# A change to a kernel

A Trainium2 kernel in raw Bass. Each change is traced through the code before it is run; then its result is given, and at the end why.

## The inputs

From the reference program:

~~~python
D_MODEL = 1024
BATCH = 1
SEQ = 512
DEPTH = 2
HEAD_DIM = 64
D_CONV = 512
D_LRU = 512
N_CONV_GROUPS = D_CONV // HEAD_DIM
N_LRU_HEADS = D_LRU // HEAD_DIM
D_MIX = D_CONV + D_LRU
D_IN = 3 * D_CONV + 2 * D_LRU
CONV_A_WIDTH = 3
CONV_B_WIDTH = 4
LRU_C = 8.0
D_FF = 3072
N_EXPERTS = 8
TOP_K = 2
D_FF_EXPERT = 3584
MOE_BLOCK = 128
N_DENSE = (DEPTH + 1) // 2
N_MOE = DEPTH // 2
EPS = 1e-6
kernel_name = "hymba_conv_rglru_moe_trunk"
_drawn_inputs = setup_inputs
def setup_inputs(seed: int = 0) -> dict:
    key = jax.random.key(seed)
    ks = jax.random.split(key, 24)
    f32 = jnp.float32
    def nrm(k, shape, fan_in):
        return jax.random.normal(k, shape, f32) * (fan_in ** -0.5)
    def gain(k, shape):
        return 1.0 + 0.05 * jax.random.normal(k, shape, f32)
    def small(k, shape):
        return 0.02 * jax.random.normal(k, shape, f32)
    u = jax.random.uniform(ks[10], (DEPTH, D_LRU), f32, 0.9, 0.999)
    s_root = u ** (1.0 / LRU_C)
    lam = jnp.log(s_root) - jnp.log1p(-s_root)
    return {
        "x": jax.random.normal(ks[0], (BATCH, SEQ, D_MODEL), f32),
        "norm_mix_g": gain(ks[1], (DEPTH, D_MODEL)),
        "w_in": nrm(ks[2], (DEPTH, D_MODEL, D_IN), D_MODEL),
        "conv_a_w": nrm(ks[3], (DEPTH, CONV_A_WIDTH, D_CONV), CONV_A_WIDTH),
        "conv_a_b": small(ks[4], (DEPTH, D_CONV)),
        "conv_b_w": nrm(ks[5], (DEPTH, CONV_B_WIDTH, D_LRU), CONV_B_WIDTH),
        "conv_b_b": small(ks[6], (DEPTH, D_LRU)),
        "lru_w_r": nrm(ks[7], (DEPTH, N_LRU_HEADS, HEAD_DIM, HEAD_DIM), HEAD_DIM),
        "lru_b_r": small(ks[8], (DEPTH, D_LRU)),
        "lru_w_i": nrm(ks[9], (DEPTH, N_LRU_HEADS, HEAD_DIM, HEAD_DIM), HEAD_DIM),
        "lru_b_i": small(ks[11], (DEPTH, D_LRU)),
        "lru_lambda": lam,
        "mix_out_g": gain(ks[12], (DEPTH, D_MIX)),
        "w_out": nrm(ks[13], (DEPTH, D_MIX, D_MODEL), D_MIX),
        "norm_ffn_g": gain(ks[14], (DEPTH, D_MODEL)),
        "ffn_w1": nrm(ks[15], (N_DENSE, D_MODEL, D_FF), D_MODEL),
        "ffn_w3": nrm(ks[16], (N_DENSE, D_MODEL, D_FF), D_MODEL),
        "ffn_w2": nrm(ks[17], (N_DENSE, D_FF, D_MODEL), D_FF),
        "router_w": nrm(ks[18], (N_MOE, D_MODEL, N_EXPERTS), D_MODEL),
        "expert_w1": nrm(ks[19], (N_MOE, N_EXPERTS, D_MODEL, D_FF_EXPERT), D_MODEL),
        "expert_w3": nrm(ks[20], (N_MOE, N_EXPERTS, D_MODEL, D_FF_EXPERT), D_MODEL),
        "expert_w2": nrm(ks[21], (N_MOE, N_EXPERTS, D_FF_EXPERT, D_MODEL), D_FF_EXPERT),
        "final_g": gain(ks[22], (D_MODEL,)),
    }
def setup_inputs(seed=0):
    import zlib
    import numpy as np
    out = dict(_drawn_inputs(seed))
    spreads = {}
    factors = {'lru_b_r': 4.31, 'lru_b_i': 5.647}
    for name, (base, spread) in spreads.items():
        noise = np.random.default_rng([zlib.crc32(name.encode()), seed]).standard_normal(out[name].shape)
        drawn = base * np.exp(spread * noise) if base else spread * noise
        out[name] = __import__('jax').numpy.asarray(drawn.astype(out[name].dtype))
    for name, factor in factors.items():
        out[name] = (out[name] * factor).astype(out[name].dtype)
    return out
~~~

## The kernel

This version passes the check below. Parts that the changes do not touch are left out, as marked.

~~~python
from contextlib import ExitStack
import concourse.bass as bass
from concourse import mybir
P = 128
F32 = mybir.dt.float32
F32R = mybir.dt.float32r
U32 = mybir.dt.uint32
I32 = mybir.dt.int32
ALU = mybir.AluOpType
ACT = mybir.ActivationFunctionType
AX = mybir.AxisListType.X
D = 1024
T = 512
KD = D // P
TB = T // P
LAYERS = 2
DC = 512
JT = DC // P
E = 8
EPS = 1e-6
RAW, CONV = 3, 6
UNIT = 2048
MIX_UNITS = 14
SECTIONS = (3, 4, 2, 0, 1)
OUT_ORDER = (0, 2, 3, 1)
FFN_G, MOE_G = 3072 // 256, 3584 // 256
HALF = T // 2
WIN = 192
MORE = (2 * T - 1) // WIN
DEEP = (T - 1) // WIN
VIS = E + MORE + 1
F0 = 2
FFN_BASE = MIX_UNITS
MIX1_BASE = FFN_BASE + 2 * 3 * FFN_G
MOE_BASE = MIX1_BASE + MIX_UNITS
MOE_F = F0 + 2 * 2 * FFN_G
BIG = 3.0e38
C_CAW, C_CAB, C_CBW, C_CBB, C_BR, C_BI, C_LAM, C_MG, C_END = 0, 24, 32, 64, 72, 80, 88, 96, 112
C_HBR, C_HBI, C_SP2 = 0, 8, 16
def build_program(nc, x, norm_mix_g, w_in, conv_a_w, conv_a_b, conv_b_w, conv_b_b, lru_w_r, lru_b_r,
                  lru_w_i, lru_b_i, lru_lambda, mix_out_g, w_out, norm_ffn_g, ffn_w1, ffn_w3, ffn_w2,
                  router_w, expert_w1, expert_w3, expert_w2, final_g, out):
    with ExitStack() as ctx:
        def sb(name, shape, dt):
            return ctx.enter_context(nc.sbuf_tensor(name, shape, dt))
        def sem(name):
            return ctx.enter_context(nc.semaphore(name))
        raw = sb("raw", [P, RAW, UNIT], F32)
        whi = sb("whi", [P, CONV, UNIT], F32R)
        wlo = sb("wlo", [P, CONV, UNIT], F32R)
        XN = sb("XN", [P, 2, KD, T], F32R)
        RES = sb("RES", [P, TB, D], F32)
        OV = sb("OV", [P, 8192], F32)
        hid = sb("hid", [P, 2, 2, HALF], F32R)
        ident = sb("ident", [P, P], F32)
        tri = sb("tri", [P, P], F32)
        ones = sb("ones", [P, P], F32)
# ... lines 58 to 60 left out
        RW = sb("RW", [P, KD, 2 * E], F32R)
        SM = sb("SM", [P, 64], F32)
# ... lines 63 to 65 left out
        tok = sb("tok", [P, TB], U32)
        lists = sb("lists", [P, 2, VIS], U32)
        idx = sb("idx", [P, 2], U32)
        table = sb("table", [1, 8], I32)
        PS = ctx.enter_context(nc.psum_tensor("PS", [P, 8, 512], F32))
        mhalf, eps1, tiny, warm = (small[:, i:i + 1] for i in range(4))
        Y = OV[:, 0:4096].rearrange("p (t n) -> p t n", t=KD)
# ... lines 73 to 75 left out
        BD = OV[:, 7168:8192].rearrange("p (g j n) -> p g j n", g=2, j=JT)
# ... lines 77 to 80 left out
        c1, s1, sl, c3, hm = (OV[:, 512 * i:512 * i + 512].rearrange("p (b n) -> p b n", b=2) for i in range(5))
        gath = OV[:, 2560:4608].rearrange("p (b n) -> p b n", b=2)
        yt = OV[:, 4608:6656].rearrange("p (b n) -> p b n", b=2)
        c1c = OV[:, 0:2048].rearrange("p (b n) -> p b n", b=2)
        gF = OV[:, 7168:8192]
        rt = [OV[:, 6656 + 32 * i:6688 + 32 * i] for i in range(16)]
        r3 = [v.rearrange("p (b e) -> p b e", b=TB) for v in rt]
        eio = r3[15]
        vec = rt[14]
        m1, i1, m2, i2, gd, zero8 = (vec[:, a:b] for a, b in ((0, 4), (4, 8), (8, 12), (12, 16), (16, 20), (24, 32)))
        extra, cum, cumx, cbase = (rt[12][:, 8 * i:8 * i + 8] for i in range(4))
# ... lines 92 to 95 left out
        x_tok = nc.dram_tensor("x_tok", [T, D], F32)
        y_rows = nc.dram_tensor("y_rows", [VIS * WIN, D], F32)
        l_rows = nc.dram_tensor("l_rows", [WIN * VIS, 1], U32)
        names = """x0 x1 x2 x3 raw0 raw1 raw2 prm_in bd_in gB_in gF_in rw_in
          const_ok bd_zero step prm_T prm_ok lam_exp sp_ok rw_hi rw_ok warm_up
          ss_done mean_done rs_done xt_done xT_done xhi_done xlo_done x_stored
          hi_done lo_done z_done xc_ready gr_used gc_used xa_used gate_done tr_done ti_done T_done S_done
          yout_done sq_done stat_done rt_done yn_done yhi_done ylo_done wout_done res_done
          w1_done w3_done w2_done c1_done s1_done sl_done c3_done s3_done hm_done hh_done hl_done
          y_evac gath_in gT_done ghi_done glo_done y_stored
          log_done log_sb gd_ok gate_exp sel_ok pos_done addr_ok list_zero zero_out list_out lists_in idx_ok turns table_ok
          stream_end fin0 fin1 fin2 fin3 fin_acc fin_ready out_done""".split()
        s = {n: sem(n) for n in names}
        def lanes(v):
            return v.rearrange("(k p) n -> p k n", p=P)
# ... lines 111 to 115 left out
        Y_TILES = ((4, 5, 0, 1), (6, 7, 2, 3))
        OUT_TILES = (0, 1, 4, 5, 6, 7, 2, 3)
        done_at = {t: i for i, t in enumerate(Y_TILES[0] + Y_TILES[1])}
        def bank(i):
            return 2 * (i % 2)
        def mix_gate(eng, l, i):
            if i >= CONV:
                eng.wait_ge(s["z_done"], 10 * l + i - CONV + 1)
            elif l > 0:
                for n in ("w1_done", "w3_done", "w2_done"):
                    eng.wait_ge(s[n], MOE_F)
        def group_gate(eng, part, f, df):
            eng.wait_ge(s[("w1_done", "w3_done", "w2_done")[part]], df + (f - 2))
        block = ctx.enter_context(nc.Block())
        @block.sync
        def _(sp):
            def load(u0, du, src, parts):
                if not (isinstance(du, int) and u0 + du < RAW):
                    sp.wait_ge(s["lo_done"], du + (u0 - RAW + 1))
                sp.dma_start(raw[:, u0 % RAW, :].rearrange("p (a b) -> p a b", a=parts), src)\
                    .then_inc(s[f"raw{u0 % RAW}"], 16)
            for b in range(TB):
                sp.dma_start(RES[:, b, :], x[0, b * P:(b + 1) * P, :]).then_inc(s[f"x{b}"], 16)
            def mixer_units(l):
                for i in range(10):
                    c = SECTIONS[i % 5] * DC + (i // 5) * 256
                    load(base_of[l] + i, 0, win_v[l][:, :, c:c + 256], KD)
                for i, o in enumerate(OUT_ORDER):
                    load(base_of[l] + 10 + i, 0, wout_v[l][:, 2 * o:2 * o + 2, :], 2)
            def group(u0, du, g, a1, a3, a2):
                load(u0, du, a1(bass.ds(g * 256, 256)), KD)
                load(u0 + 1, du, a3(bass.ds(g * 256, 256)), KD)
                load(u0 + 2, du, a2(bass.ds(g * 2, 2)), 2)
            def expert_group(e, g, du):
                def of(v, a, b):
                    return v[:, bass.ds(e, 1), a, b].rearrange("p e k n -> p (e k) n")
                group(MOE_BASE, du, g, lambda c: of(e1_v, slice(0, KD), c), lambda c: of(e3_v, slice(0, KD), c),
                      lambda k: of(e2_v, k, slice(0, D)))
            mixer_units(0)
            with sp.Fori(0, 2) as h:
                with sp.Fori(0, FFN_G) as g:
                    group(FFN_BASE, h * (3 * FFN_G) + g * 3, g, lambda c: w1_v[:, :, c], lambda c: w3_v[:, :, c],
                          lambda k: w2_v[:, k, :])
            mixer_units(1)
            with sp.Fori(0, E) as v:
                with sp.Fori(0, MOE_G) as g:
                    expert_group(v, g, v * (3 * MOE_G) + g * 3)
            sp.wait_ge(s["table_ok"], 1)
            n_more = sp.value_load(table[0:1, 7:8], min_val=0, max_val=MORE)
            expert_group(sp.value_load(table[0:1, 0:1], min_val=0, max_val=E - 1), 0, E * 3 * MOE_G)
            with sp.Fori(0, MORE) as j:
                with sp.If(j < n_more):
                    e = sp.value_load(table[0:1, bass.ds(j, 1)], min_val=0, max_val=E - 1)
                    with sp.Fori(1, MOE_G) as g:
                        expert_group(e, g, j * (3 * MOE_G) + g * 3 + E * 3 * MOE_G)
                    after = sp.value_load(table[0:1, bass.ds(j + 1, 1)], min_val=0, max_val=E - 1)
                    expert_group(after, 0, j * (3 * MOE_G) + (E + 1) * 3 * MOE_G)
                with sp.Else():
                    sp.nop()
            for b in range(TB):
                sp.wait_ge(s["fin_ready"], b + 1)
                sp.dma_start(out[0, b * P:(b + 1) * P, :], RES[:, b, :]).then_inc(s["out_done"], 16)
            sp.wait_ge(s["out_done"], 16 * TB)
        @block.scalar
        def _(act):
            for n in ("c1_done", "sl_done", "c3_done", "hh_done"):
                act.sem_inc(s[n], F0)
            def split(u0, du, q):
                r = u0 % RAW
                act.wait_ge(s[f"raw{r}"], q * 16 + 16 * (u0 // RAW + 1))
                act.activation(whi[:, u0 % CONV, :], raw[:, r, :], ACT.Copy).then_inc(s["hi_done"], 1)
            def mix_split(l, i):
                mix_gate(act, l, i)
                split(base_of[l] + i, 0, 0)
            def squares(n, scratch):
                if n >= 2:
                    act.wait_ge(s["ss_done"], n - 1)
                act.activation(scratch, RES[:, n % TB, :], ACT.Square,
                               accum_out=SM[:, n:n + 1]).then_inc(s["ss_done"], 1)
            def x_hi(n):
                b = n % TB
                act.wait_ge(s["xT_done"], n + 1)
                src = PS[:, 4 + 2 * (b % 2):6 + 2 * (b % 2), :].rearrange("p a (k n) -> p (a k) n", n=P)
                act.activation(XN[:, 0, :, b * P:(b + 1) * P], src, ACT.Copy).then_inc(s["xhi_done"], 1)
            def norm(q, ready):
                for b in range(TB):
                    act.wait_ge(*ready(b))
                    squares(q * TB + b, junk[:, b % 2, :])
                    if b:
                        x_hi(q * TB + b - 1)
                x_hi(q * TB + TB - 1)
# ... lines 207 to 222 left out
            def pair_squares(l, p):
                act.wait_ge(s["yout_done"], 8 * l + 2 * p + 2)
                if l + p:
                    act.wait_ge(s["stat_done"], 4 * l + p)
                t = Y_TILES[p // 2][2 * (p % 2)]
                act.activation(sq, Y[:, t:t + 2, :], ACT.Square).then_inc(s["sq_done"], 1)
            def pair_root(l, p):
                act.wait_ge(s["stat_done"], 4 * l + p + 1)
                act.activation(PS[:, 6:8, :], PS[:, 6:8, :], ACT.Sqrt, bias=eps1).then_inc(s["rt_done"], 1)
            def y_hi(l, t):
                act.wait_ge(s["yn_done"], 8 * l + done_at[t] + 1)
                act.activation(XN[:, 0, t, :], Y[:, t, :], ACT.Copy).then_inc(s["yhi_done"], 1)
# ... lines 235 to 269 left out
            def hidden(u0, du, q, f0, df, n):
                def ahead(i):
                    group_gate(act, i % 3, f0 + 2 + 2 * (i // 3), df)
                    split(u0 + i, du, q)
                for i in range(4):
                    b, f = i % 2, f0 + i
                    act.wait_ge(s["w1_done"], df + (f + 1))
                    act.activation(c1[:, b, 0:n], PS[:, b, n:2 * n], ACT.Copy).then_inc(s["c1_done"], 1)
                    if b == 0:
                        ahead(3 * (i // 2))
                    act.wait_ge(s["s1_done"], df + (f + 1))
                    act.activation(sl[:, b, 0:n], s1[:, b, 0:n], ACT.Silu).then_inc(s["sl_done"], 1)
                    act.wait_ge(s["w3_done"], df + (f + 1))
                    act.activation(c3[:, b, 0:n], PS[:, 2 + b, n:2 * n], ACT.Copy).then_inc(s["c3_done"], 1)
                    if b == 1:
                        ahead(3 * (i // 2) + 1)
                    act.wait_ge(s["hm_done"], df + (f + 1))
                    act.wait_ge(s["w2_done"], df + (f - 1))
                    act.activation(hid[:, b, 0, 0:n], hm[:, b, 0:n], ACT.Copy).then_inc(s["hh_done"], 1)
                    if b == 1:
                        ahead(3 * (i // 2) + 2)
            def visit(i):
                act.wait_ge(s["gT_done"], i + 1)
                for b in range(4):
                    act.activation(XN[:, 0, 2 * b:2 * b + 2, 0:WIN],
                                   PS[:, b, 0:2 * WIN].rearrange("p (k n) -> p k n", k=2),
                                   ACT.Copy).then_inc(s["ghi_done"], 1)
                with act.Fori(0, MOE_G // 2) as g:
                    hidden(MOE_BASE + 3, i * (3 * MOE_G) + g * 6, i * MOE_G + g * 2, MOE_F,
                           i * (2 * MOE_G) + g * 4, WIN)
                act.wait_ge(s["w2_done"], i * (2 * MOE_G) + (MOE_F + 2 * MOE_G))
                act.wait_ge(s["y_stored"], i * 32 + 16)
                act.activation(yt[:, 0, :].rearrange("p (a n) -> p a n", a=2), PS[:, 4:6, :],
                               ACT.Copy).then_inc(s["y_evac"], 1)
            act.wait_ge(s["prm_ok"], 1)
            act.activation(lamw[:, 8:16], lamw[:, 0:8], ACT.Exp, scale=-1.0).then_inc(s["lam_exp"], 1)
            for i in range(2):
                mix_split(0, i)
            act.wait_ge(s["rw_in"], 16)
            act.activation(RW[:, :, 0:E], praw, ACT.Copy).then_inc(s["rw_hi"], 1)
            act.wait_ge(s["sp_ok"], 1)
            for l in range(LAYERS):
                if l:
                    act.wait_ge(s["zero_out"], 1)
                norm(2 * l, (lambda b: (s[f"x{b}"], 16)) if l == 0 else (lambda b: (s["y_evac"], 4)))
                for i in range(2 if l == 0 else 3, CONV):
# ... lines 316 to 323 left out
                if l == 0:
                    act.activation(warm, mhalf, ACT.Silu).then_inc(s["warm_up"], 1)
                    for h in range(2):
                        with act.Fori(0, FFN_G // 2) as g:
                            hidden(FFN_BASE + 3 + h * 3 * FFN_G, g * 6, g * 2, F0 + h * 2 * FFN_G, g * 4, HALF)
            act.wait_ge(s["log_done"], 1)
            act.activation(r3[0], PS[:, 0, 0:64].rearrange("p (b e) -> p b e", b=TB)[:, :, E:2 * E],
                           ACT.Copy).then_inc(s["log_sb"], 1)
            act.wait_ge(s["gd_ok"], 1)
            act.activation(gates[:, 1, :], gd, ACT.Exp).then_inc(s["gate_exp"], 1)
            act.wait_ge(s["warm_up"], 1)
            act.activation(warm, mhalf, ACT.Silu).then_inc(s["warm_up"], 1)
            with act.Fori(0, E) as v:
                visit(v)
            act.wait_ge(s["table_ok"], 1)
            n_more = act.value_load(table[0:1, 7:8], min_val=0, max_val=MORE)
            with act.Fori(0, MORE) as j:
                with act.If(j < n_more):
                    visit(j + E)
                with act.Else():
                    act.nop()
            for b in range(TB):
                act.wait_ge(s["fin_acc"], b + 1)
                squares(4 * TB + b, c1c[:, b % 2, :])
        @block.vector
        def _(dve):
# ... lines 350 to 352 left out
            def step(ins):
                steps[0] += 1
                ins.then_inc(s["step"], 1)
                dve.wait_ge(s["step"], steps[0])
            def split(u0, du):
                dve.wait_ge(s["hi_done"], du + (u0 + 1))
                w = u0 % CONV
                dve.tensor_tensor(wlo[:, w, :], raw[:, u0 % RAW, :], whi[:, w, :].bitcast(F32),
                                  ALU.subtract).then_inc(s["lo_done"], 1)
            def mix_split(l, i):
                mix_gate(dve, l, i)
                split(base_of[l] + i, 0)
            def mean(n):
                dve.wait_ge(s["ss_done"], n + 1)
                dve.tensor_scalar(SM[:, 20 + n:21 + n], SM[:, n:n + 1], 1.0 / D, EPS, ALU.mult,
                                  ALU.add).then_inc(s["mean_done"], 1)
            def x_lo(n):
                b = n % TB
                dve.wait_ge(s["xhi_done"], n + 1)
                src = PS[:, 4 + 2 * (b % 2):6 + 2 * (b % 2), :].rearrange("p a (k n) -> p (a k) n", n=P)
                cols = slice(b * P, (b + 1) * P)
                dve.tensor_tensor(XN[:, 1, :, cols], src, XN[:, 0, :, cols].bitcast(F32),
                                  ALU.subtract).then_inc(s["xlo_done"], 1)
# ... lines 376 to 393 left out
            def conv(dst, src, w, bias, width, last):
                step(dve.tensor_scalar(dst, src, prm[:, w(width - 1):w(width - 1) + 1], prm[:, bias:bias + 1],
                                       ALU.mult, ALU.add))
                for back in range(1, width):
                    c = w(width - 1 - back)
                    ins = dve.scalar_tensor_tensor(dst[:, back:T], src[:, 0:T - back], prm[:, c:c + 1],
                                                   dst[:, back:T], ALU.mult, ALU.add)
                    if back == width - 1 and last:
                        ins.then_inc(s[last], 1)
                    else:
                        step(ins)
# ... lines 405 to 418 left out
            def pair_norm(l, p):
                dve.wait_ge(s["rt_done"], 4 * l + p + 1)
                step(dve.reciprocal(PS[:, 6:8, :], PS[:, 6:8, :]))
                for c in range(2):
                    t = Y_TILES[p // 2][2 * (p % 2) + c]
                    g = C_MG + 8 * l + t
                    dve.scalar_tensor_tensor(Y[:, t, :], Y[:, t, :], prm[:, g:g + 1], PS[:, 6 + c, :], ALU.mult,
                                             ALU.mult).then_inc(s["yn_done"], 1)
            def y_lo(l, t):
                dve.wait_ge(s["yhi_done"], 8 * l + OUT_TILES.index(t) + 1)
                dve.tensor_tensor(XN[:, 1, t, :], Y[:, t, :], XN[:, 0, t, :].bitcast(F32),
                                  ALU.subtract).then_inc(s["ylo_done"], 1)
# ... lines 431 to 475 left out
            def add_mixer(l):
                def add(b):
                    dve.wait_ge(s["wout_done"], TB * l + b + 1)
                    p = 2 * (b % 2)
                    dve.tensor_tensor(RES[:, b, :].rearrange("p (a n) -> p a n", a=2),
                                      RES[:, b, :].rearrange("p (a n) -> p a n", a=2), PS[:, p:p + 2, :],
                                      ALU.add).then_inc(s["res_done"], 1)
                return add
            def hidden(u0, du, f0, df, n):
                def ahead(i):
                    group_gate(dve, i % 3, f0 + 2 + 2 * (i // 3), df)
                    split(u0 + i, du)
                for i in range(4):
                    b, f = i % 2, f0 + i
                    dve.wait_ge(s["c1_done"], df + (f + 1))
                    dve.tensor_tensor(s1[:, b, 0:n], PS[:, b, 0:n], c1[:, b, 0:n],
                                      ALU.add).then_inc(s["s1_done"], 1)
                    if b == 0:
                        ahead(3 * (i // 2))
                    dve.wait_ge(s["c3_done"], df + (f + 1))
                    dve.tensor_tensor(hm[:, b, 0:n], PS[:, 2 + b, 0:n], c3[:, b, 0:n],
                                      ALU.add).then_inc(s["s3_done"], 1)
                    dve.wait_ge(s["s3_done"], df + (f + 1))
                    dve.wait_ge(s["sl_done"], df + (f + 1))
                    dve.tensor_tensor(hm[:, b, 0:n], hm[:, b, 0:n], sl[:, b, 0:n],
                                      ALU.mult).then_inc(s["hm_done"], 1)
                    dve.wait_ge(s["hh_done"], df + (f + 1))
                    dve.tensor_tensor(hid[:, b, 1, 0:n], hm[:, b, 0:n], hid[:, b, 0, 0:n].bitcast(F32),
                                      ALU.subtract).then_inc(s["hl_done"], 1)
                    if b == 1:
                        ahead(3 * (i // 2) + 1)
                        ahead(3 * (i // 2) + 2)
            def visit(i):
                for b in range(4):
                    dve.wait_ge(s["ghi_done"], i * 4 + (b + 1))
                    dst = slice(2 * b, 2 * b + 2)
                    dve.tensor_tensor(XN[:, 1, dst, 0:WIN], PS[:, b, 0:2 * WIN].rearrange("p (k n) -> p k n", k=2),
                                      XN[:, 0, dst, 0:WIN].bitcast(F32), ALU.subtract).then_inc(s["glo_done"], 1)
                with dve.Fori(0, MOE_G // 2) as g:
                    hidden(MOE_BASE + 3, i * (3 * MOE_G) + g * 6, MOE_F, i * (2 * MOE_G) + g * 4, WIN)
                dve.wait_ge(s["w2_done"], i * (2 * MOE_G) + (MOE_F + 2 * MOE_G))
                dve.wait_ge(s["y_stored"], i * 32 + 16)
                dve.tensor_copy(yt[0:WIN - P, 1, :].rearrange("p (a n) -> p a n", a=2),
                                PS[0:WIN - P, 6:8, :]).then_inc(s["y_evac"], 1)
            dve.wait_ge(s["prm_T"], 1)
            step(dve.tensor_copy(prm[:, :], PS[:, 4, 0:C_END]))
            lam = prm[:, C_LAM:C_LAM + 8]
# ... lines 523 to 561 left out
            def each(v):
                return v.unsqueeze(2).broadcast_to([P, TB, E])
            def every(v):
                return v.unsqueeze(1).broadcast_to([P, TB, E])
# ... lines 566 to 569 left out
            def pick(v, m, i, mask):
                step(dve.tensor_reduce(m, v, AX, ALU.max))
                step(dve.tensor_tensor(eq, v, each(m), ALU.is_equal))
                step(dve.scalar_tensor_tensor(eq, eio, -float(E), eq, ALU.add, ALU.mult))
                step(dve.tensor_reduce(i, eq, AX, ALU.min))
                step(dve.scalar_tensor_tensor(mask, eio, -float(E), each(i), ALU.add, ALU.is_equal))
# ... lines 576 to 583 left out
            for b in range(TB):
                ins = dve.tensor_tensor(pre3[:, b + 1, :], pre3[:, b, :], r3[10][:, b, :], ALU.add)
                if b < TB - 1:
                    step(ins)
            ins.then_inc(s["sel_ok"], 1)
            dve.wait_ge(s["sel_ok"], 1)
            dve.tensor_tensor(gd, m2, m1, ALU.subtract).then_inc(s["gd_ok"], 1)
            step(dve.memset(zero8, 0.0))
            dve.wait_ge(s["pos_done"], 1)
            step(dve.tensor_copy(pos, PS[:, 1, 0:40]))
            rank = pos[:, 0:32].rearrange("p (b e) -> p b e", b=TB)
            count = pos[:, 32:40]
            wn, ad = r3[11], r3[13]
            step(dve.tensor_scalar(extra, count, float(WIN), None, ALU.is_gt))
            for d in range(2, DEEP + 1):
                step(dve.scalar_tensor_tensor(extra, count, float(WIN * d), extra, ALU.is_gt, ALU.add))
            step(dve.tensor_tensor_scan(cum, extra, zero8, 0.0, ALU.add, ALU.add))
# ... lines 601 to 613 left out
            for n, k in enumerate((k1, k2)):
# ... lines 615 to 617 left out
                if n == 0:
                    step(ins)
            ins.then_inc(s["addr_ok"], 1)
            step(dve.memset(m1, 0.0))
            ev = rt[0]
# ... lines 623 to 627 left out
            if MORE + 1 < 7:
                step(dve.memset(ev[:, MORE + 1:7], 0.0))
            dve.tensor_copy(table[:, :], ev[0:1, 0:8]).then_inc(s["table_ok"], 1)
            dve.wait_ge(s["gate_exp"], 1)
            step(dve.tensor_scalar(gates[:, 0, :], gates[:, 1, :], 1.0, None, ALU.add))
            step(dve.reciprocal(gates[:, 0, :], gates[:, 0, :]))
            step(dve.tensor_tensor(gates[:, 1, :], gates[:, 1, :], gates[:, 0, :], ALU.mult))
            with dve.Fori(0, E) as v:
                visit(v)
            dve.wait_ge(s["table_ok"], 1)
            n_more = dve.value_load(table[0:1, 7:8], min_val=0, max_val=MORE)
            with dve.Fori(0, MORE) as j:
                with dve.If(j < n_more):
                    visit(j + E)
                with dve.Else():
                    dve.nop()
            dve.sem_inc(s["stream_end"], 1)
            dve.wait_ge(s["gF_in"], 16)
            for b in range(TB + 1):
# ... lines 647 to 660 left out
        def _(pool):
            def rsqrt(n):
                pool.wait_ge(s["mean_done"], n + 1)
                pool.tensor_tensor(SM[:, 40 + n:41 + n], SM[:, 20 + n:21 + n], mhalf, ALU.pow).then_inc(s["rs_done"], 1)
            def gain(q, g):
                pool.dma_start(gB, g.partition_broadcast(P)).then_inc(s["gB_in"], 16)
            def gate_weights(l):
                for n, w in enumerate((lru_w_r, lru_w_i)):
                    v = w[l].rearrange("(j two) d e -> two d j e", two=2)
                    for h in range(2):
                        pool.dma_start(BD[64 * h:64 * h + 64, n, :, 64 * h:64 * h + 64], v[h]).then_inc(s["bd_in"], 16)
# ... lines 672 to 684 left out
            def made(ins):
                k[0] += 1
                ins.then_inc(s["bd_zero"], 1)
# ... lines 688 to 732 left out
            pool.sem_inc(s["zero_out"], 1)
# ... lines 734 to 760 left out
            def held(semaphore, value):
                pool.wait_ge(semaphore, value)
                pool.sem_inc(s["turns"], 1)
            def gather(v, first=False):
                if not first:
                    held(s["gT_done"], v)
                pool.tensor_copy(idx[:, :], lists[:, :, 0] if first else
                                 lists[:, :, bass.ds(v, 1)].rearrange("p b one -> p (b one)")
                                 ).then_inc(s["idx_ok"], 1)
                held(s["idx_ok"], 1 if first else v + 1)
                for n, (a, b) in enumerate(blocks):
                    pool.indirect_dma_start(gath[0:b - a, n, :], None, x_tok[:, :],
                                            bass.IndirectOffsetOnAxis(idx[0:b - a, n:n + 1], 0)
                                            ).then_inc(s["gath_in"], 16)
            def visit(i):
                gather(i + 1)
                held(s["y_evac"], i * 2 + 6)
                for n, (a, b) in enumerate(blocks):
                    pool.dma_start(y_v[a:b, bass.ds(i, 1), :].rearrange("s v n -> s (v n)"),
                                   yt[0:b - a, n, :]).then_inc(s["y_stored"], 16)
                held(s["y_stored"], i * 32 + 48)
                held(s["gath_in"], i * 32 + 64)
            gather(0, first=True)
            with pool.Fori(0, E) as v:
                visit(v)
            pool.wait_ge(s["table_ok"], 1)
            n_more = pool.value_load(table[0:1, 7:8], min_val=0, max_val=MORE)
            with pool.Fori(0, MORE) as j:
                with pool.If(j < n_more):
                    visit(j + E)
                with pool.Else():
                    pool.nop()
            pool.wait_ge(s["stream_end"], 1)
            for b in range(TB):
                if b >= RAW:
# ... lines 796 to 803 left out
        def _(pe):
            for n in ("w1_done", "w3_done", "w2_done"):
                pe.sem_inc(s[n], F0)
            def mm(out_, lhsT, rhs, start, stop):
                return pe.matmul(out_, lhsT, rhs, start=start, stop=stop, skip_group_check=True)
            def x_T(q, b):
# ... lines 810 to 825 left out
            def z_tile(l, i, c):
                w = (base_of[l] + i) % CONV
                o = PS[:, bank(i) + c, :]
                for k in range(KD):
                    a = slice(k * 256 + c * P, k * 256 + c * P + P)
                    mm(o, whi[:, w, a], XN[:, 0, k, :], k == 0, False)
                    mm(o, whi[:, w, a], XN[:, 1, k, :], False, False)
                    ins = mm(o, wlo[:, w, a], XN[:, 0, k, :], False, k == KD - 1)
                if c:
                    ins.then_inc(s["z_done"], 1)
            def z_waits(l, i):
                pe.wait_ge(s["lo_done"], base_of[l] + i + 1)
                if i >= 2:
                    jj, sec = (i - 2) // 5, (i - 2) % 5
                    used, v = (("xc_ready", 4 * l + 2 * jj + 2), ("gr_used", 2 * l + jj + 1),
                               ("gc_used", 2 * l + jj + 1), ("xa_used", 2 * l + jj + 1),
                               ("yout_done", 8 * l + 4 * jj + 4))[sec]
                    pe.wait_ge(s[used], v)
                elif l:
                    pe.wait_ge(s["s1_done"], MOE_F)
                    pe.wait_ge(s["s3_done"], MOE_F)
            def gate_mm(l, jj, c):
                j = 2 * jj + c
                m = l * JT + j
                pe.wait_ge(s["xc_ready"], m + 1)
                if j == 0:
                    pe.wait_ge(s["bd_in"], 64 * (l + 1))
                else:
                    pe.wait_ge(s["ti_done"], m)
                mm(PS[:, 4, :], BD[:, 0, j, :], xc[:, c, :], True, True)
                mm(PS[:, 5, :], BD[:, 1, j, :], xc[:, c, :], True, True).then_inc(s["gate_done"], 1)
            def stat(l, p):
                pe.wait_ge(s["sq_done"], 4 * l + p + 1)
                if p:
                    pe.wait_ge(s["yn_done"], 8 * l + 2 * p)
                for c in range(2):
                    ins = mm(PS[:, 6 + c, :], groups[:, :], sq[:, c, :], True, True)
                ins.then_inc(s["stat_done"], 1)
# ... lines 864 to 903 left out
            def up(u0, du, f0, df, t, n, xo):
                b = t % 2
                for part, done, free in ((0, "w1_done", "s1_done"), (1, "w3_done", "s3_done")):
                    u = u0 + 3 * (t // 2) + part
                    if b == 0:
                        pe.wait_ge(s["lo_done"], du + (u + 1))
                    pe.wait_ge(s[free], df + (f0 + t - 1))
                    bk = 2 * part + b
                    w = u % CONV
                    for k in range(KD):
                        a = slice(k * 256 + b * P, k * 256 + b * P + P)
                        mm(PS[:, bk, 0:2 * n], whi[:, w, a], XN[:, :, k, xo:xo + n], k == 0, False)
                        ins = mm(PS[:, bk, 0:n], wlo[:, w, a], XN[:, 0, k, xo:xo + n], False, k == KD - 1)
                    ins.then_inc(s[done], 1)
            def down(u0, du, f0, df, t, blocks, first, last):
                b = t % 2
                u = u0 + 3 * (t // 2) + 2
                if b == 0:
                    pe.wait_ge(s["lo_done"], du + (u + 1))
                pe.wait_ge(s["hl_done"], df + (f0 + t + 1))
                w = u % CONV
                for n, (lo, hi) in enumerate(blocks):
                    for xs, ws in ((0, whi), (0, wlo), (1, whi)):
                        for h in range(2):
                            a = b * D + h * 512
                            ins = mm(PS[0:hi - lo, 4 + 2 * n + h, :], hid[:, b, xs, lo:hi], ws[:, w, a:a + 512],
                                     first and xs == 0 and ws is whi, last and xs == 1)
                ins.then_inc(s["w2_done"], 1)
            def channel_mixer(u0, du, f0, df, tiles, n, xo, free):
                blocks = ((0, P), (P, n))
                up(u0, du, f0, df, 0, n, xo)
                up(u0, du, f0, df, 1, n, xo)
                if free is not None:
                    pe.wait_ge(s["y_evac"], free)
                down(u0, du, f0, df, 0, blocks, True, False)
                loops = (tiles - 4) // 4
                with pe.Fori(0, loops) as it:
                    for d in range(2, 6):
                        up(u0, it * 6 + du, f0, it * 4 + df, d, n, xo)
                        down(u0, it * 6 + du, f0, it * 4 + df, d - 1, blocks, False, False)
                for t in range(4 * loops + 2, tiles):
                    up(u0, du, f0, df, t, n, xo)
                    down(u0, du, f0, df, t - 1, blocks, False, False)
                down(u0, du, f0, df, tiles - 1, blocks, False, True)
            def visit(i):
                pe.wait_ge(s["gath_in"], i * 32 + 32)
                pe.wait_ge(s["s1_done"], i * (2 * MOE_G) + MOE_F)
                pe.wait_ge(s["s3_done"], i * (2 * MOE_G) + MOE_F)
                for k in range(KD):
                    for n, (a, b) in enumerate(((0, P), (P, WIN))):
                        ins = pe.transpose(PS[:, k // 2, (k % 2) * WIN + a:(k % 2) * WIN + b],
                                           gath[0:b - a, n, k * P:(k + 1) * P], ident[0:b - a, 0:b - a])
                ins.then_inc(s["gT_done"], 1)
                pe.wait_ge(s["glo_done"], i * 4 + 4)
                channel_mixer(MOE_BASE, i * (3 * MOE_G), MOE_F, i * (2 * MOE_G), 2 * MOE_G, WIN, 0, i * 2 + 4)
            pe.wait_ge(s["prm_in"], 128)
            pe.wait_ge(s["const_ok"], 1)
            pe.transpose(PS[:, 4, 0:C_END], prow[0:C_END, :], ident[0:C_END, 0:C_END]).then_inc(s["prm_T"], 1)
# ... lines 962 to 970 left out
            for b in range(TB):
                c = 2 * E * b
                for k in range(KD):
                    mm(PS[:, 0, c:c + 2 * E], XN[:, 0, k, b * P:(b + 1) * P], RW[:, k, :], k == 0, False)
                    ins = mm(PS[:, 0, c:c + E], XN[:, 1, k, b * P:(b + 1) * P], RW[:, k, 0:E], False, k == KD - 1)
            ins.then_inc(s["log_done"], 1)
            pe.wait_ge(s["sel_ok"], 1)
            mm(PS[:, 1, 0:32], tri[:, :], rt[10], True, False)
            mm(PS[:, 1, 0:32], ones[:, :], pre[:, 0:32], False, True)
            mm(PS[:, 1, 32:40], ones[:, :], pre[:, 32:40], True, True).then_inc(s["pos_done"], 1)
            with pe.Fori(0, E) as v:
                visit(v)
            pe.wait_ge(s["table_ok"], 1)
            n_more = pe.value_load(table[0:1, 7:8], min_val=0, max_val=MORE)
            with pe.Fori(0, MORE) as j:
                with pe.If(j < n_more):
                    visit(j + E)
                with pe.Else():
                    pe.nop()
_INS = ["x", "norm_mix_g", "w_in", "conv_a_w", "conv_a_b", "conv_b_w", "conv_b_b", "lru_w_r", "lru_b_r",
        "lru_w_i", "lru_b_i", "lru_lambda", "mix_out_g", "w_out", "norm_ffn_g", "ffn_w1", "ffn_w3", "ffn_w2",
        "router_w", "expert_w1", "expert_w3", "expert_w2", "final_g"]
def kernel(**inputs):
# ... lines 994 to 997 left out
    arrays, args = {}, []
    for name in _INS:
        a = np.ascontiguousarray(inputs[name])
        arrays[f"in_{name}"] = a
        args.append(nc.dram_tensor(f"in_{name}", a.shape, mybir.dt.from_np(a.dtype), kind="ExternalInput").ap())
    args.append(nc.dram_tensor("out_0", (1, T, D), F32, kind="ExternalOutput").ap())
# ... lines 1004 to 1007 left out
~~~

## The check

Each version is built for the chip and then run in the instruction-level simulator with its race detector on. The run must end, and the outputs must be finite and agree with the reference within bounds. A version can fail by a data race, a semaphore race, a deadlock, NaN or inf, wrong values, a read of memory that it has not written, or a refusal by the build. The simulator fills memory that was never written with NaN and refuses most reads of bytes that still belong to an earlier tile.

## Change 1, to the kernel above

~~~diff
--- before.py
+++ after.py
@@ -26,6 +26,7 @@
 FFN_G, MOE_G = 3072 // 256, 3584 // 256
 HALF = T // 2
 WIN = 192
+SIZES = (128, 160, WIN)
 MORE = (2 * T - 1) // WIN
 DEEP = (T - 1) // WIN
 VIS = E + MORE + 1
@@ -35,6 +36,7 @@
 MOE_BASE = MIX1_BASE + MIX_UNITS
 MOE_F = F0 + 2 * 2 * FFN_G
 BIG = 3.0e38
+assert WIN - P <= P // 2
 C_CAW, C_CAB, C_CBW, C_CBB, C_BR, C_BI, C_LAM, C_MG, C_END = 0, 24, 32, 64, 72, 80, 88, 96, 112
 C_HBR, C_HBI, C_SP2 = 0, 8, 16
 def build_program(nc, x, norm_mix_g, w_in, conv_a_w, conv_a_b, conv_b_w, conv_b_b, lru_w_r, lru_b_r,
@@ -51,7 +53,7 @@
         XN = sb("XN", [P, 2, KD, T], F32R)
         RES = sb("RES", [P, TB, D], F32)
         OV = sb("OV", [P, 8192], F32)
-        hid = sb("hid", [P, 2, 2, HALF], F32R)
+        hid = sb("hid", [P, 2, 2 * HALF], F32R)
         ident = sb("ident", [P, P], F32)
         tri = sb("tri", [P, P], F32)
         ones = sb("ones", [P, P], F32)
@@ -66,6 +68,7 @@
         tok = sb("tok", [P, TB], U32)
         lists = sb("lists", [P, 2, VIS], U32)
         idx = sb("idx", [P, 2], U32)
+        sizes = sb("sizes", [1, E], I32)
         table = sb("table", [1, 8], I32)
         PS = ctx.enter_context(nc.psum_tensor("PS", [P, 8, 512], F32))
         mhalf, eps1, tiny, warm = (small[:, i:i + 1] for i in range(4))
@@ -82,6 +85,7 @@
         gath = OV[:, 2560:4608].rearrange("p (b n) -> p b n", b=2)
         yt = OV[:, 4608:6656].rearrange("p (b n) -> p b n", b=2)
         c1c = OV[:, 0:2048].rearrange("p (b n) -> p b n", b=2)
+        ylo = OV[0:WIN - P, 0:1024].rearrange("p (a n) -> p a n", a=2)
         gF = OV[:, 7168:8192]
         rt = [OV[:, 6656 + 32 * i:6688 + 32 * i] for i in range(16)]
         r3 = [v.rearrange("p (b e) -> p b e", b=TB) for v in rt]
@@ -102,8 +106,8 @@
           hi_done lo_done z_done xc_ready gr_used gc_used xa_used gate_done tr_done ti_done T_done S_done
           yout_done sq_done stat_done rt_done yn_done yhi_done ylo_done wout_done res_done
           w1_done w3_done w2_done c1_done s1_done sl_done c3_done s3_done hm_done hh_done hl_done
-          y_evac gath_in gT_done ghi_done glo_done y_stored
-          log_done log_sb gd_ok gate_exp sel_ok pos_done addr_ok list_zero zero_out list_out lists_in idx_ok turns table_ok
+          y_part y_evac gath_in gT_done ghi_done glo_done y_stored
+          log_done log_sb gd_ok gate_exp sel_ok pos_done addr_ok list_zero zero_out list_out lists_in idx_ok turns sizes_ok table_ok
           stream_end fin0 fin1 fin2 fin3 fin_acc fin_ready out_done""".split()
         s = {n: sem(n) for n in names}
         def lanes(v):
@@ -126,6 +130,29 @@
                     eng.wait_ge(s[n], MOE_F)
         def group_gate(eng, part, f, df):
             eng.wait_ge(s[("w1_done", "w3_done", "w2_done")[part]], df + (f - 2))
+        def hid_lo(n):
+            if n == HALF:
+                return ((HALF, 0, n),)
+            return ((HALF, 0, P),) + (((n, P, n),) if n > P else ())
+        def first_windows(eng, visit):
+            eng.wait_ge(s["sizes_ok"], 1)
+            with eng.Fori(0, E) as v:
+                c = eng.value_load(sizes[0:1, bass.ds(v, 1)], min_val=0, max_val=len(SIZES) - 1)
+                with eng.If(c < 1):
+                    visit(v, SIZES[0])
+                with eng.Else():
+                    with eng.If(c < 2):
+                        visit(v, SIZES[1])
+                    with eng.Else():
+                        visit(v, SIZES[2])
+        def further_windows(eng, visit, *args):
+            eng.wait_ge(s["table_ok"], 1)
+            n_more = eng.value_load(table[0:1, 7:8], min_val=0, max_val=MORE)
+            with eng.Fori(0, MORE) as j:
+                with eng.If(j < n_more):
+                    visit(j + E, *args)
+                with eng.Else():
+                    eng.nop()
         block = ctx.enter_context(nc.Block())
         @block.sync
         def _(sp):
@@ -285,19 +312,27 @@
                         ahead(3 * (i // 2) + 1)
                     act.wait_ge(s["hm_done"], df + (f + 1))
                     act.wait_ge(s["w2_done"], df + (f - 1))
-                    act.activation(hid[:, b, 0, 0:n], hm[:, b, 0:n], ACT.Copy).then_inc(s["hh_done"], 1)
+                    act.activation(hid[:, b, 0:n], hm[:, b, 0:n], ACT.Copy).then_inc(s["hh_done"], 1)
                     if b == 1:
                         ahead(3 * (i // 2) + 2)
-            def visit(i):
+            def x_split(i):
                 act.wait_ge(s["gT_done"], i + 1)
                 for b in range(4):
                     act.activation(XN[:, 0, 2 * b:2 * b + 2, 0:WIN],
                                    PS[:, b, 0:2 * WIN].rearrange("p (k n) -> p k n", k=2),
                                    ACT.Copy).then_inc(s["ghi_done"], 1)
+            def visit(i, n):
+                act.wait_ge(s["y_evac"], i * 2 + 4)
                 with act.Fori(0, MOE_G // 2) as g:
                     hidden(MOE_BASE + 3, i * (3 * MOE_G) + g * 6, i * MOE_G + g * 2, MOE_F,
-                           i * (2 * MOE_G) + g * 4, WIN)
+                           i * (2 * MOE_G) + g * 4, n)
+                x_split(i + 1)
                 act.wait_ge(s["w2_done"], i * (2 * MOE_G) + (MOE_F + 2 * MOE_G))
+                if n > P:
+                    m = n - P
+                    act.activation(ylo[0:m], PS[m:2 * m, 6:8, :], ACT.Copy).then_inc(s["y_part"], 1)
+                else:
+                    act.sem_inc(s["y_part"], 1)
                 act.wait_ge(s["y_stored"], i * 32 + 16)
                 act.activation(yt[:, 0, :].rearrange("p (a n) -> p a n", a=2), PS[:, 4:6, :],
                                ACT.Copy).then_inc(s["y_evac"], 1)
@@ -333,15 +368,9 @@
             act.activation(gates[:, 1, :], gd, ACT.Exp).then_inc(s["gate_exp"], 1)
             act.wait_ge(s["warm_up"], 1)
             act.activation(warm, mhalf, ACT.Silu).then_inc(s["warm_up"], 1)
-            with act.Fori(0, E) as v:
-                visit(v)
-            act.wait_ge(s["table_ok"], 1)
-            n_more = act.value_load(table[0:1, 7:8], min_val=0, max_val=MORE)
-            with act.Fori(0, MORE) as j:
-                with act.If(j < n_more):
-                    visit(j + E)
-                with act.Else():
-                    act.nop()
+            x_split(0)
+            first_windows(act, visit)
+            further_windows(act, visit, WIN)
             for b in range(TB):
                 act.wait_ge(s["fin_acc"], b + 1)
                 squares(4 * TB + b, c1c[:, b % 2, :])
@@ -500,23 +529,32 @@
                     dve.tensor_tensor(hm[:, b, 0:n], hm[:, b, 0:n], sl[:, b, 0:n],
                                       ALU.mult).then_inc(s["hm_done"], 1)
                     dve.wait_ge(s["hh_done"], df + (f + 1))
-                    dve.tensor_tensor(hid[:, b, 1, 0:n], hm[:, b, 0:n], hid[:, b, 0, 0:n].bitcast(F32),
-                                      ALU.subtract).then_inc(s["hl_done"], 1)
+                    pieces = hid_lo(n)
+                    for to, lo, hi in pieces:
+                        ins = dve.tensor_tensor(hid[:, b, to:to + hi - lo], hm[:, b, lo:hi],
+                                                hid[:, b, lo:hi].bitcast(F32), ALU.subtract)
+                    ins.then_inc(s["hl_done"], 1)
                     if b == 1:
                         ahead(3 * (i // 2) + 1)
                         ahead(3 * (i // 2) + 2)
-            def visit(i):
+            def x_split(i):
                 for b in range(4):
                     dve.wait_ge(s["ghi_done"], i * 4 + (b + 1))
                     dst = slice(2 * b, 2 * b + 2)
                     dve.tensor_tensor(XN[:, 1, dst, 0:WIN], PS[:, b, 0:2 * WIN].rearrange("p (k n) -> p k n", k=2),
                                       XN[:, 0, dst, 0:WIN].bitcast(F32), ALU.subtract).then_inc(s["glo_done"], 1)
+            def visit(i, n):
                 with dve.Fori(0, MOE_G // 2) as g:
-                    hidden(MOE_BASE + 3, i * (3 * MOE_G) + g * 6, MOE_F, i * (2 * MOE_G) + g * 4, WIN)
-                dve.wait_ge(s["w2_done"], i * (2 * MOE_G) + (MOE_F + 2 * MOE_G))
-                dve.wait_ge(s["y_stored"], i * 32 + 16)
-                dve.tensor_copy(yt[0:WIN - P, 1, :].rearrange("p (a n) -> p a n", a=2),
-                                PS[0:WIN - P, 6:8, :]).then_inc(s["y_evac"], 1)
+                    hidden(MOE_BASE + 3, i * (3 * MOE_G) + g * 6, MOE_F, i * (2 * MOE_G) + g * 4, n)
+                x_split(i + 1)
+                dve.wait_ge(s["y_part"], i + 1)
+                if n > P:
+                    dve.wait_ge(s["y_stored"], i * 32 + 16)
+                    m = n - P
+                    dve.tensor_tensor(yt[0:m, 1, :].rearrange("p (a n) -> p a n", a=2), PS[0:m, 6:8, :],
+                                      ylo[0:m], ALU.add).then_inc(s["y_evac"], 1)
+                else:
+                    dve.sem_inc(s["y_evac"], 1)
             dve.wait_ge(s["prm_T"], 1)
             step(dve.tensor_copy(prm[:, :], PS[:, 4, 0:C_END]))
             lam = prm[:, C_LAM:C_LAM + 8]
@@ -589,11 +627,16 @@
             dve.wait_ge(s["sel_ok"], 1)
             dve.tensor_tensor(gd, m2, m1, ALU.subtract).then_inc(s["gd_ok"], 1)
             step(dve.memset(zero8, 0.0))
+            step(dve.memset(yt[0:WIN - P, 1, :], 0.0))
             dve.wait_ge(s["pos_done"], 1)
             step(dve.tensor_copy(pos, PS[:, 1, 0:40]))
             rank = pos[:, 0:32].rearrange("p (b e) -> p b e", b=TB)
             count = pos[:, 32:40]
             wn, ad = r3[11], r3[13]
+            step(dve.tensor_scalar(cum, count, float(SIZES[0]), None, ALU.is_gt))
+            step(dve.scalar_tensor_tensor(cum, count, float(SIZES[1]), cum, ALU.is_gt, ALU.add))
+            dve.tensor_copy(sizes[:, :], cum[0:1, :]).then_inc(s["sizes_ok"], 1)
+            dve.wait_ge(s["sizes_ok"], 1)
             step(dve.tensor_scalar(extra, count, float(WIN), None, ALU.is_gt))
             for d in range(2, DEEP + 1):
                 step(dve.scalar_tensor_tensor(extra, count, float(WIN * d), extra, ALU.is_gt, ALU.add))
@@ -632,15 +675,9 @@
             step(dve.tensor_scalar(gates[:, 0, :], gates[:, 1, :], 1.0, None, ALU.add))
             step(dve.reciprocal(gates[:, 0, :], gates[:, 0, :]))
             step(dve.tensor_tensor(gates[:, 1, :], gates[:, 1, :], gates[:, 0, :], ALU.mult))
-            with dve.Fori(0, E) as v:
-                visit(v)
-            dve.wait_ge(s["table_ok"], 1)
-            n_more = dve.value_load(table[0:1, 7:8], min_val=0, max_val=MORE)
-            with dve.Fori(0, MORE) as j:
-                with dve.If(j < n_more):
-                    visit(j + E)
-                with dve.Else():
-                    dve.nop()
+            x_split(0)
+            first_windows(dve, visit)
+            further_windows(dve, visit, WIN)
             dve.sem_inc(s["stream_end"], 1)
             dve.wait_ge(s["gF_in"], 16)
             for b in range(TB + 1):
@@ -783,13 +820,7 @@
             gather(0, first=True)
             with pool.Fori(0, E) as v:
                 visit(v)
-            pool.wait_ge(s["table_ok"], 1)
-            n_more = pool.value_load(table[0:1, 7:8], min_val=0, max_val=MORE)
-            with pool.Fori(0, MORE) as j:
-                with pool.If(j < n_more):
-                    visit(j + E)
-                with pool.Else():
-                    pool.nop()
+            further_windows(pool, visit)
             pool.wait_ge(s["stream_end"], 1)
             for b in range(TB):
                 if b >= RAW:
@@ -923,14 +954,21 @@
                 pe.wait_ge(s["hl_done"], df + (f0 + t + 1))
                 w = u % CONV
                 for n, (lo, hi) in enumerate(blocks):
+                    if n and hi < 2 * P:
+                        for ws in (whi, wlo):
+                            for h in range(2):
+                                a = b * D + h * 512
+                                ins = mm(PS[0:2 * (hi - P), 6 + h, :], hid[:, b, P:2 * hi - P], ws[:, w, a:a + 512],
+                                         first and ws is whi, last and ws is wlo)
+                        continue
                     for xs, ws in ((0, whi), (0, wlo), (1, whi)):
                         for h in range(2):
                             a = b * D + h * 512
-                            ins = mm(PS[0:hi - lo, 4 + 2 * n + h, :], hid[:, b, xs, lo:hi], ws[:, w, a:a + 512],
+                            ins = mm(PS[:, 4 + 2 * n + h, :], hid[:, b, xs * HALF + lo:xs * HALF + hi], ws[:, w, a:a + 512],
                                      first and xs == 0 and ws is whi, last and xs == 1)
                 ins.then_inc(s["w2_done"], 1)
-            def channel_mixer(u0, du, f0, df, tiles, n, xo, free):
-                blocks = ((0, P), (P, n))
+            def channel_mixer(u0, du, f0, df, tiles, n, xo, free, between=None):
+                blocks = ((0, P), (P, n)) if n > P else ((0, P),)
                 up(u0, du, f0, df, 0, n, xo)
                 up(u0, du, f0, df, 1, n, xo)
                 if free is not None:
@@ -944,8 +982,10 @@
                 for t in range(4 * loops + 2, tiles):
                     up(u0, du, f0, df, t, n, xo)
                     down(u0, du, f0, df, t - 1, blocks, False, False)
+                if between:
+                    between()
                 down(u0, du, f0, df, tiles - 1, blocks, False, True)
-            def visit(i):
+            def gT(i):
                 pe.wait_ge(s["gath_in"], i * 32 + 32)
                 pe.wait_ge(s["s1_done"], i * (2 * MOE_G) + MOE_F)
                 pe.wait_ge(s["s3_done"], i * (2 * MOE_G) + MOE_F)
@@ -954,8 +994,10 @@
                         ins = pe.transpose(PS[:, k // 2, (k % 2) * WIN + a:(k % 2) * WIN + b],
                                            gath[0:b - a, n, k * P:(k + 1) * P], ident[0:b - a, 0:b - a])
                 ins.then_inc(s["gT_done"], 1)
+            def visit(i, n):
                 pe.wait_ge(s["glo_done"], i * 4 + 4)
-                channel_mixer(MOE_BASE, i * (3 * MOE_G), MOE_F, i * (2 * MOE_G), 2 * MOE_G, WIN, 0, i * 2 + 4)
+                channel_mixer(MOE_BASE, i * (3 * MOE_G), MOE_F, i * (2 * MOE_G), 2 * MOE_G, n, 0, i * 2 + 4,
+                              lambda: gT(i + 1))
             pe.wait_ge(s["prm_in"], 128)
             pe.wait_ge(s["const_ok"], 1)
             pe.transpose(PS[:, 4, 0:C_END], prow[0:C_END, :], ident[0:C_END, 0:C_END]).then_inc(s["prm_T"], 1)
@@ -978,15 +1020,9 @@
             mm(PS[:, 1, 0:32], tri[:, :], rt[10], True, False)
             mm(PS[:, 1, 0:32], ones[:, :], pre[:, 0:32], False, True)
             mm(PS[:, 1, 32:40], ones[:, :], pre[:, 32:40], True, True).then_inc(s["pos_done"], 1)
-            with pe.Fori(0, E) as v:
-                visit(v)
-            pe.wait_ge(s["table_ok"], 1)
-            n_more = pe.value_load(table[0:1, 7:8], min_val=0, max_val=MORE)
-            with pe.Fori(0, MORE) as j:
-                with pe.If(j < n_more):
-                    visit(j + E)
-                with pe.Else():
-                    pe.nop()
+            gT(0)
+            first_windows(pe, visit)
+            further_windows(pe, visit, WIN)
 _INS = ["x", "norm_mix_g", "w_in", "conv_a_w", "conv_a_b", "conv_b_w", "conv_b_b", "lru_w_r", "lru_b_r",
         "lru_w_i", "lru_b_i", "lru_lambda", "mix_out_g", "w_out", "norm_ffn_g", "ffn_w1", "ffn_w3", "ffn_w2",
         "router_w", "expert_w1", "expert_w3", "expert_w2", "final_g"]
~~~

### Trace

**Step 1. Inventory, in diff order.**
- Constants: `SIZES = (128, 160, 192)`, assert 64 <= 64.
- `hid` becomes [P, 2, 512], the same bytes. `sizes` [1, 8] I32 is new. `ylo` = OV[0:64, 0:1024].
- Semaphores `y_part` and `sizes_ok`.
- Helpers `hid_lo`, `first_windows` (three-way branch), `further_windows`.
- ACT: flat hi write; `x_split(i)`; visit waits `y_evac`, runs the loop, `x_split(i + 1)`, then `ylo`, then yt block 0.
- DVE: lo write in pieces; visit adds PS 6:8 and `ylo`; yt block 1 memset; `sizes` computed through `cum`.
- Pool: helper only.
- PE: packed block 1 in `down`; `gT(i + 1)` before the last `down`.

**Step 2. hid layout.**
- n=192: hi in 0:192. `hid_lo` gives (256, 0, 128) and (192, 128, 192), so the lo parts sit at 256:384 and 192:256. PE block 1 reads `P:2 * hi - P` = 128:256, 64 hi then 64 lo columns, giving output partitions 0:128.
- n=160: lo of 128:160 lands at 160:192. PE reads 128:192, output partitions 0:64.
- n=128: lo at 256:384, and the only block reads 0:128 and 256:384.
- n=256 (dense FFN): lo at 256:512; `hi < 2 * P` is 256 < 256, false, so the general path reads 128:256 and 384:512. Its `PS[:, ...]` takes 128 rows, which matches.

The second DVE piece writes n:2n-128 and reads 128:n, with no overlap. Only the last piece increments `hl_done`. Does that cover the first? The Trainium skill's PSUM page calls the VectorE queue strict FIFO, so the later completion follows the earlier.

**Step 3. Packed sums.** For each of banks 6 and 7, whi has start on the first tile and wlo follows without it, onto the same partitions and columns. Rows 0:m hold hi·(whi+wlo), rows m:2m hold lo·(whi+wlo). Their sum is the old three-term result plus lo·lo, which is only more exact. Start partitions m are 32 or 64. ACT reads `PS[m:2*m, 6:8, :]`, all of it written. The DVE add has one PSUM input, one SBUF input and an SBUF output; the SBUF operands start at partition 0. Legal.

**Step 4. hid reuse across sizes.** Tile f writes after `w2_done >= df + (f - 1)`. For tile 0 of visit i this is MOE_F + 28i - 1: tile 26 of the previous visit, the last user of b=0, is complete. For tile 1 the value is MOE_F + 28i, covering tile 27. A different n cannot overwrite a live lo part.

**Step 5. Early transpose.** Does `gT(i + 1)` overwrite banks 0-3 in use? It waits `s1_done` and `s3_done` >= MOE_F + 28(i+1). Both come from DVE reads that themselves waited for `c1_done` and `c3_done`, so all 28 tiles' reads are over. XN: ACT waits `gT_done >= i + 2`, and PE completes in issue order, so every `up` of visit i has read XN. Next, `up(0)` waits `glo_done >= 4(i+1) + 4`; those DVE reads follow `ghi_done`, so both readers have left the banks.

Gather: PE wants `gath_in` 32(i+1)+32 = 32i+64. Pool's visit(i) issues `gather(i + 1)` after `gT_done >= i+1`, which is gT(i), already issued before visit i. gath occupies OV 2560:4608, clear of hm, which ends at 2560, and of yt at 4608.

**Step 6. Can this placement deadlock?** Last trip, tile 27. ACT's hh(27) needs `w2_done` for 26 tiles (0..25), issued before gT. `ahead(5)` needs 26 as well. DVE reaches s3(27) after hl(26), which needs hh(26) and 25 tiles. So s1 and s3 reach 28, gT runs, and `down(27)` waits hl(27), which DVE issues before `x_split(i + 1)`. ACT's x_split follows its last hh. Then ACT waits `w2_done` full, increments `y_part`, and DVE continues. Pool's gather(i+1) needs pool's visit(i-1) finished, hence y_evac 2i+4 and the stores; ACT and DVE supplied those at the end of visit i-1. No cycle.

Final extra trip: i+1 reaches at most E+MORE = 13, and VIS = 14. That gather was already in the old pool code, so the extra transposes and splits consume existing data.

**Step 7. ylo over c1 and s1.** c1's last DVE reader is ordered by `s1_done`, and s1's last reader is ACT itself, whose read is covered by ACT's `hm_done` wait, since DVE's multiply waits `sl_done`. Next visit ACT writes c1 only after `y_evac >= 2(i+1)+4`, which includes DVE's add. Visit 0 wants 4, the value the layer-1 norm already waited for. DVE writes s1 after the new c1, so it is safe too.

**Step 8. y_evac and y_part.** DVE lost its own `w2_done` wait; does `y_part` replace it? ACT increments it only past `w2_done` full, and with n > P on completion of its read of banks 6:8, so the ACT and DVE reads of them do not collide. ACT then reads banks 4:6 beside DVE's 6:8: different banks.

With n=128 the increments are bare `sem_inc`. The PSUM page warns that sequencer increments do not signal completion. Here neither engine touches banks 6:8 or yt block 1, and pending DVE splits are covered by `glo_done`. Can DVE's increment for visit i stand in for ACT's from visit i-1? No: it follows c1 of visit i, which ACT issues after `y_evac >= 2i+4`. So 2i+6 means both. With n > P, yt writes wait `y_stored` 32i+16, the pool's count after visit i-1.

**Step 9. Stored rows.** The pool stores yt[0:64, 1] always. If the first expert has n=128, those bytes come from the new memset, waited by `step`. With n=160, rows 32:64 are zero or stale, and belong to ranks at or above the count. The memset covers OV 5632:6656; rt starts at 6656. Whether `pre`, which PE may still be reading, lies there is in left-out lines and stays open.

**Step 10. sizes.** count > 128 plus count > 160 gives 0, 1 or 2, so ≤128, ≤160, and the rest map to sufficient n. `cum` is rewritten by the scan only after DVE waits `sizes_ok`. ACT, DVE and PE wait on it before loading, so all take one branch. Later windows always use 192. Space: 32 bytes more; the total cannot be formed because tensors are left out.

**Step 11. Weighing.** No fault follows from the printed lines. The riskiest new overlap is the next visit's c1 write over `ylo`, which DVE's add reads, closed by `act.wait_ge(s["y_evac"], i * 2 + 4)`; the next is gT's write to banks 0-3, closed by the `s1_done` and `s3_done` waits. The residual risk is the unseen tenant of yt block 1 and the nested branches in the build. The forecast is a pass.

Verdict before the run: it passes the check (chance of passing: 83 in 100).

### Result

The version passed the check.

## Why change 1 passed

A near version was refused by the build:

~~~text
AssertionError: matmul: the stationary operand (lhsT) lowers to [[1024, 128], [256, 2], [1, 64]], which must be a [K, M] pattern with exactly one free dimension (got 3 dims including the partition dim); slice or rearrange lhsT so its free dims merge (the compiler back end: "RHS AP can only have one free dimension")
  line 990, in visit: channel_mixer(MOE_BASE, i * (3 * MOE_G), MOE_F, i * (2 * MOE_G), 2 * MOE_G, n, 0, i * 2 + 4,
  line 967, in channel_mixer: down(u0, du, f0, df, 0, blocks, True, False)
  line 952, in down: ins = mm(PS[:, 6 + h, :], hid[:, b, :, P:WIN], ws[:, w, a:a + 512],
  line 830, in mm: return pe.matmul(out_, lhsT, rhs, start=start, stop=stop, skip_group_check=True)
~~~

From that version to this one (the hunks that bear on the fault; 4 others are left out):

~~~diff
--- before.py
+++ after.py
@@ -54,5 +54,5 @@
         RES = sb("RES", [P, TB, D], F32)
         OV = sb("OV", [P, 8192], F32)
-        hid = sb("hid", [P, 2, 2, HALF], F32R)
+        hid = sb("hid", [P, 2, 2 * HALF], F32R)
         ident = sb("ident", [P, P], F32)
         tri = sb("tri", [P, P], F32)
@@ -131,4 +131,8 @@
         def group_gate(eng, part, f, df):
             eng.wait_ge(s[("w1_done", "w3_done", "w2_done")[part]], df + (f - 2))
+        def hid_lo(n):
+            if n == HALF:
+                return ((HALF, 0, n),)
+            return ((HALF, 0, P),) + (((n, P, n),) if n > P else ())
         def first_windows(eng, visit):
             eng.wait_ge(s["sizes_ok"], 1)
@@ -525,6 +530,9 @@
                                       ALU.mult).then_inc(s["hm_done"], 1)
                     dve.wait_ge(s["hh_done"], df + (f + 1))
-                    dve.tensor_tensor(hid[:, b, 1, 0:n], hm[:, b, 0:n], hid[:, b, 0, 0:n].bitcast(F32),
-                                      ALU.subtract).then_inc(s["hl_done"], 1)
+                    pieces = hid_lo(n)
+                    for to, lo, hi in pieces:
+                        ins = dve.tensor_tensor(hid[:, b, to:to + hi - lo], hm[:, b, lo:hi],
+                                                hid[:, b, lo:hi].bitcast(F32), ALU.subtract)
+                    ins.then_inc(s["hl_done"], 1)
                     if b == 1:
                         ahead(3 * (i // 2) + 1)
@@ -950,5 +959,5 @@
                             for h in range(2):
                                 a = b * D + h * 512
-                                ins = mm(PS[:, 6 + h, :], hid[:, b, :, P:WIN], ws[:, w, a:a + 512],
+                                ins = mm(PS[0:2 * (hi - P), 6 + h, :], hid[:, b, P:2 * hi - P], ws[:, w, a:a + 512],
                                          first and ws is whi, last and ws is wlo)
                         continue
~~~

The place most likely to break is the packed second block, where one stationary operand must carry both the hi and the lo tail. The near version wrote `hid[:, b, :, P:WIN]` over `[P, 2, 2, HALF]`. That lowers to `[[1024, 128], [256, 2], [1, 64]]`: two free dimensions, since the two tails start 256 elements apart and each is only 64 long. The rule comes from the message: lhsT must be "a [K, M] pattern with exactly one free dimension".

The passing version makes the two tails neighbours. `hid` is flat, `[P, 2, 2 * HALF]`, and `hid_lo(n)` returns `((n, P, n),)` for the tail, so DVE writes the lo columns directly behind the hi columns. For n = 192, hi sits at 128:192 and lo at 192:256. For n = 160 they sit at 128:160 and 160:192. `hid[:, b, P:2 * hi - P]` is then one run of 128 or 64 columns, matching the `2 * (hi - P)` output rows.

The first 128 lo columns stay at 256:384, clear of either run. The dense FFN keeps its lo half at 256:512, because `hid_lo` returns `((HALF, 0, n),)` there. `hl_done`, on the last piece, precedes the read.

On a chip. No chip run of this version is shown, and a pass in the simulator leaves that open.

The trace in hindsight. The forecast was right. Step 2 decided it: it counted the packed ranges as 128:256 and 128:192, one run each. It never stated that the stationary operand may have only one free dimension, so it closed the refusal only by its numbers. Step 9 left `pre`, in left-out lines, beside the yt memset at OV 5632:6656, and Step 11 left the nested branches in the build. The pass settles the branches for the build and shows no failure from the memset in the simulator. Step 10 left the space total open, and the build accepted it.

To carry over. When a change packs two pieces of a tile into one stationary matmul operand, write out the operand's pattern and check that its free dimensions merge into one for every size; if they do not, have the writers place the pieces side by side, or slice the operand into separate matmuls.
